# A change to a kernel

A Trainium2 kernel in raw Bass. Each change is traced through the code before it is run; then its result is given, and at the end why.

## The inputs

From the reference program:

~~~python
D_MODEL = 1024
BATCH = 1
SEQ = 1024
DEPTH = 1
PLE_DIM = 256
ATTN_HEADS = 8
ATTN_KV_HEADS = 2
ATTN_HEAD_DIM = 64
ATTN_GROUPS = ATTN_HEADS // ATTN_KV_HEADS
WINDOW = 128
ATTN_BLOCK = 128
ROPE_THETA = 10000.0
DN_HEADS = 4
DN_HEAD_DIM = 128
DN_CONV = 4
DN_CHUNK = 64
D_FF = 4 * D_MODEL
EPS = 1e-6
ATTN_Q = ATTN_HEADS * ATTN_HEAD_DIM
ATTN_KV = ATTN_KV_HEADS * ATTN_HEAD_DIM
DN_W = DN_HEADS * DN_HEAD_DIM
MIX_WIDTH = ATTN_Q + DN_W
SPLIT_SIZES = (ATTN_Q, ATTN_KV, ATTN_KV, DN_W, DN_W, DN_W, DN_W, DN_HEADS, DN_HEADS)
D_IN = sum(SPLIT_SIZES)
CONV_CH = 3 * DN_W
D_MIX = D_MODEL
POOL_WINDOWS = (2, 4, 8, 16)
POOL_GROUPS = len(POOL_WINDOWS)
POOL_CH = 64
POOL_WIDTH = POOL_GROUPS * POOL_CH
MAX_WIN = max(POOL_WINDOWS)
HGRN_WIDTH = D_MIX - POOL_WIDTH
HGRN_HEAD_DIM = 128
HGRN_HEADS = HGRN_WIDTH // HGRN_HEAD_DIM
CHUNK = 64
D_FF_2 = 4 * D_MODEL
RMS_EPS = 1e-5
IN_WIDTH = POOL_WIDTH + 4 * HGRN_WIDTH
_drawn_inputs = setup_inputs
def setup_inputs(seed=0):
    out = dict(first_inputs(seed))
    for name, value in second_inputs(seed + 1).items():
        if name != "x":
            out[name + "_2"] = value
    return out
def setup_inputs(seed=0):
    import zlib
    import numpy as np
    out = dict(_drawn_inputs(seed))
    spreads = {}
    factors = {'norm_mix': 3.431,
     'dn_norm': 5.731,
     'sinks': 64.0,
     'norm_mlp': 8.507,
     'norm_ple': 200.0,
     'p': 6.068,
     'w_ple_gate': 8.0,
     'w_ple_proj': 6.09}
    for name, (base, spread) in spreads.items():
        noise = np.random.default_rng([zlib.crc32(name.encode()), seed]).standard_normal(out[name].shape)
        drawn = base * np.exp(spread * noise) if base else spread * noise
        out[name] = __import__('jax').numpy.asarray(drawn.astype(out[name].dtype))
    for name, factor in factors.items():
        out[name] = (out[name] * factor).astype(out[name].dtype)
    return out
~~~

## The kernel

This version passes the check below. Parts that the changes do not touch are left out, as marked.

~~~python
from contextlib import ExitStack
import numpy as np
import concourse.bass as bass
from concourse import mybir
F32 = mybir.dt.float32
F32R = mybir.dt.float32r
I32 = mybir.dt.int32
ACT = mybir.ActivationFunctionType
ALU = mybir.AluOpType
AX_X = mybir.AxisListType.X
P = 128
SEQ = 1024
D = 1024
KT = D // P
HALF = 512
HD = 64
# ... lines 17 to 23 left out
NPAIR = FF // (2 * P)
DCH = 4
U_ORDER, D_ORDER = (1, 7, 5, 6, 2, 3, 4), (1, 2, 6, 5, 3, 7, 4)
U_STEPS, D_STEPS = 7 * (NPAIR - 1), 28 * DCH
STEPS = U_STEPS + D_STEPS
# ... lines 29 to 34 left out
UNITS_OUT = KT + 1
# ... lines 36 to 44 left out
U_MLP2 = U_WO2 + UNITS_OUT
# ... lines 46 to 48 left out
USES_OUT = 2 * KT - 1
# ... lines 50 to 55 left out
V_MLP2 = V_WO2 + USES_OUT
SM = 32
C_IDENT, C_ONES, C_TRI, C_DECAY, C_SMALL = 0, P, 2 * P, 3 * P, 4 * P
C_ROWS = C_SMALL + 6 * SM
C_POOLT = C_ROWS + 3 + 64
C_POOLW = C_POOLT + 2 * 16
C_EPS = C_POOLW + 2
CONSTS = C_EPS + 6
(G_MIX, G_MLP, G_PLE, G_FIN, G_MIX2, G_MLP2, G_FIN2) = range(0, 7 * KT, KT)
# ... lines 65 to 69 left out
P_SCALE = P_SINK + QH
P_HGN = P_SCALE + 2
PARAMS = P_HGN + HG_H
POOL_STEPS = (10, 24)
E_1, E_128, E_2, E_ONE, E_ZERO = range(5)
def constants():
# ... lines 76 to 106 left out
    half = HD // 2
# ... lines 108 to 113 left out
def build(nc, w_stream, w_up, w_down, x_t, p_t, params, pool_w, consts, att_masks, rope_cos, rope_sin, h_spill, h_ops,
          out_t):
    ctx = ExitStack()
    with ctx:
# ... lines 118 to 126 left out
        res = place("res", [P, KT, SEQ])
        x_at = at[0]
        x_hi = place("x_hi", [P, KT, SEQ], F32R)
        out_sq = place("out_sq", [P, KT, SEQ], F32, x_at)
# ... lines 131 to 139 left out
        r_tok = place("r_tok", [P, SEQ])
        tmp = place("tmp", [P, 2, SEQ])
        cst = place("cst", [P, CONSTS])
        par = place("par", [P, PARAMS])
# ... lines 144 to 155 left out
        mid = ctx.enter_context(nc.psum_tensor("mid", [P, 4, HALF], F32))
# ... lines 157 to 166 left out
        LEFT, RIGHT = slice(0, HALF), slice(HALF, SEQ)
# ... lines 168 to 188 left out
        def added(b, c, q, m):
            return (b * DCH + c) * 40 + 4 * sum(DOWN_ADDS[:q]) + (m + 1) * DOWN_ADDS[q]
# ... lines 191 to 217 left out
        def step_index(c, q, m):
            return U_STEPS + 28 * c + 4 * q + m
# ... lines 220 to 230 left out
        QUARTER = SEQ // 4
        norm_sums, norm_log, norm_rows = mid[:, 1, 0:QUARTER], tmp[:, 1, 0:QUARTER], mid[:, :, 0:QUARTER]
# ... lines 233 to 239 left out
        def factors(n):
            return n + 1 if n < 3 else n - 1
# ... lines 242 to 255 left out
        ones = cst[:, C_ONES:C_ONES + P]
# ... lines 257 to 270 left out
        def later(ap, w, j):
            first = (0, 3 * w, 5 * w)[j]
# ... lines 273 to 292 left out
        def from_banks(first_bank, banks, first, n, rows=slice(0, P)):
# ... lines 294 to 310 left out
        sq_done = sem("sq_done")
        acc_done = sem("acc_done")
        norm_psum = sem("norm_psum")
        ln_done = sem("ln_done")
        r_ready = sem("r_ready")
# ... lines 316 to 351 left out
        def _(sp):
            sp.dma_start(state[:, 0:2, :].rearrange("p a b -> p (a b)"), w_stream[0][:, 0:KT * SM]).then_inc(w_loaded[0], 16)
            sp.dma_start(par[:, :], params).then_inc(params_in, 16)
            for j in range(KT):
                sp.dma_start(res[:, j, :], x_t[:, j, :]).then_inc(x_in[j], 16)
# ... lines 357 to 360 left out
                elif j == 3:
                    sp.dma_start(cst[:, :], consts).then_inc(consts_in, 16)
# ... lines 363 to 370 left out
            def mlp(b, u0, prefetch):
# ... lines 372 to 376 left out
                def load_h(o):
# ... lines 378 to 380 left out
                    if o < 2:
                        sp.wait_ge(s["step_done"], b * STEPS + LAST_PAIR + 1)
                    else:
                        sp.wait_ge(s["h_lo"], (b * 7 * DCH + o - 1) * 4)
# ... lines 385 to 409 left out
                for i in range(1, NPAIR):
                    g = b * STEPS + 7 * (i - 1)
                    if i < NPAIR - 1:
                        sp.wait_ge(s["part_lo"], g + 4)
# ... lines 414 to 416 left out
                        sp.wait_ge(s["part_lo"], g + 5)
                        load_up(i + 1, A12)
                        if i == 1:
                            store_h22(0)
                            store_h11(0)
                            sp.wait_ge(s["part_lo"], g + 7)
# ... lines 423 to 425 left out
                    else:
                        load_h(0)
                        store_rest(i - 1, (2, 7))
                        sp.wait_ge(s["step_done"], g + 3)
# ... lines 430 to 434 left out
                    if 1 < i < NPAIR - 1:
                        sp.wait_ge(s["part_lo"], g + 7)
# ... lines 437 to 439 left out
                sp.wait_ge(s["step_done"], b * STEPS + LAST_PAIR + 6)
# ... lines 441 to 445 left out
                sp.wait_ge(s["part_lo"], b * STEPS + U_STEPS)
                for k, unit in enumerate(prefetch):
                    sp.dma_start(w_raw[:, unit % 2, :], w_stream[unit]).then_inc(w_loaded[unit % 2], 16)
                for c in range(DCH):
                    more = c < DCH - 1
                    def parts_used(q):
                        sp.wait_ge(s["part_lo"], b * STEPS + step_index(c, q, 3) + 1)
# ... lines 453 to 455 left out
                    if more:
                        sp.wait_ge(s["down_sum"], (b * DCH + c + 1) * 16)
# ... lines 458 to 467 left out
                        parts_used(6)
                        load_down(c + 1, A22)
                        load_h(7 * c + 9)
            units(4, U_PROJ)
            mlp(0, U_MLP1, (U_PROJ, U_PROJ + 1))
            units(U_PROJ + 2, UNITS - 1)
# ... lines 474 to 483 stand in the diff
            def split(slot, loaded, started, n):
                pool.wait_ge(w_loaded[slot], loaded)
                pool.wait_ge(unit_started, started)
                nc.gpsimd.tensor_tensor(idle[:, 0:1], idle[:, 1:2], idle[:, 1:2], ALU.add)
                for part in PIECES:
                    ins = nc.gpsimd.tensor_scalar(w_hi[:, slot, part], w_raw[:, slot, part], 1.0, None, ALU.mult)
# ... lines 490 to 496 left out
            def units(first, last):
                with pool.Fori(first // 2, last // 2) as i:
# ... lines 499 to 507 left out
            def mlp(b, u0):
                for g in range(STEPS):
                    if b == 0 and g == PROJ_SPLIT:
                        proj_lo()
                    pool.wait_ge(s["part_hi"], b * STEPS + g + 1)
                    low, high, raw = half_slot(w_lo, u0, g), half_slot(w_hi, u0, g), weight_source(u0, g)
                    for n in range(HALF // P):
                        part = slice(n * P, (n + 1) * P)
                        ins = nc.gpsimd.tensor_tensor(low[:, part], raw[:, part], high[:, part], ALU.subtract)
                    ins.then_inc(s["part_lo"], 1)
            units(2, U_PROJ)
            mlp(0, U_MLP1)
# ... lines 520 to 528 left out
        def _(pe):
            def mm(out, w, x, start, stop):
                return nc.tensor.matmul(out, w, x, start=start, stop=stop)
# ... lines 532 to 594 left out
            def sum_rows(out2, src, sem_out):
                for b in range(2):
                    ins = mm(out2[:, b * HALF:(b + 1) * HALF], ones, src[:, b * HALF:(b + 1) * HALF], True, True)
                ins.then_inc(sem_out, 1)
            def quarter_sums(bank, src, sem_out, first=0):
                for q in range(4):
                    ins = mm(mid[32 * q:32 * q + 32, bank, first:first + QUARTER], ones[:, 0:32],
                             src[:, q * QUARTER:(q + 1) * QUARTER], True, True)
                ins.then_inc(sem_out, 1)
            def quarter_rows(first, src, sem_out):
                for q in range(4):
                    ins = mm(mid[:, q, first:first + QUARTER], ones[32 * q:32 * q + 1, :], src[32 * q:32 * q + 1, 0:QUARTER],
                             True, True)
                ins.then_inc(sem_out, 1)
            def square_sum(n, j, sq):
                pe.wait_ge(sq_done, n * KT + j + 1)
                for q in range(4):
                    ins = mm(norm_sums[32 * q:32 * q + 32, :], ones[:, 0:32], sq[:, q * QUARTER:(q + 1) * QUARTER],
                             j == 0, j == KT - 1)
                ins.then_inc(acc_done, 1)
            def log_rows(n):
                pe.wait_ge(ln_done, factors(n))
                for q in range(4):
                    ins = mm(norm_rows[:, q, :], ones[32 * q:32 * q + 1, :], norm_log[32 * q:32 * q + 1, :], True, True)
                ins.then_inc(norm_psum, 1)
# ... lines 620 to 624 left out
            def high_first(unit, use, t, x_count, full=pair_full):
                if t < KT:
                    pe.wait_ge(hi_done, x_count + t)
                    part_of_product(unit, use, unit % 2, use % 2, [t], KT, 0, P, X_HI, X_LO, passes=(0, 2), full=full, final=1)
                if t >= X_LAG:
                    pe.wait_ge(x_ready, x_count + t - X_LAG)
                    part_of_product(unit, use, unit % 2, use % 2, [t - X_LAG], KT, 0, P, X_HI, X_LO, passes=(1,), full=full,
                                    final=1)
            def proj_with_norm(unit, use, n, squares, x_count, full=pair_full):
                for t in range(KT + X_LAG):
                    high_first(unit, use, t, x_count, full)
                    if t in (1, 4):
                        for j in range(0 if t == 1 else 4, 4 if t == 1 else KT):
# ... lines 638 to 643 stand in the diff
                    whi, wlo = half_slot(w_hi, u0, g), half_slot(w_lo, u0, g)
                    hi, lo = x
                    out = bank(g, v0)
                    cols = [slice(j * P, (j + 1) * P) for j in range(4)]
                    if not lo_last:
                        for j in range(4):
                            if lo_ready is not None:
                                pe.wait_ge(*lo_ready(j))
                            mm(out, whi[:, cols[j]], hi[:, j, :], j == 0, False)
                            mm(out, whi[:, cols[j]], lo[:, j, :], False, False)
                        pe.wait_ge(s["part_lo"], b * STEPS + g + 1)
                        for j in range(4):
                            ins = mm(out, wlo[:, cols[j]], hi[:, j, :], False, j == 3)
                    else:
                        for j in range(4):
                            pe.wait_ge(*hi_ready(j))
                            mm(out, whi[:, cols[j]], hi[:, j, :], j == 0, False)
                        pe.wait_ge(s["part_lo"], b * STEPS + g + 1)
                        for j in range(4):
                            mm(out, wlo[:, cols[j]], hi[:, j, :], False, False)
                        for j in range(4):
                            pe.wait_ge(*lo_ready(j))
                            ins = mm(out, whi[:, cols[j]], lo[:, j, :], False, j == 3)
                    ins.then_inc(s["step_done"], 1)
                proj_with_norm(u0, v0, norm, [mix[:, j, :] for j in OUT_ORDER], split * KT + 1, full=s["up_full"])
                proj(u0 + 1, v0 + 1, u0 + 1, v0 + 1, full=s["up_full"])
                def bank_read(g):
                    old = g - 8
                    if g == 0:
                        pe.wait_ge(r_ready, factor_ready(norm))
# ... lines 674 to 681 left out
                    elif old >= U_STEPS:
                        old -= U_STEPS
                        pe.wait_ge(s["down_add"], added(b, old // 28, old % 28 // 4, old % 4))
                for i in range(1, NPAIR):
                    for k, p in enumerate(U_ORDER):
# ... lines 687 to 692 left out
                for c in range(DCH):
                    for q in range(7):
                        o = 7 * c + q
                        for m in range(4):
                            hi_ready = lo_ready = None
                            lo_last = m == 0 and (c, q) in ((0, 0), (DCH - 1, 6))
                            if m == 0:
                                hi_ready = lambda j: (s["h_hi"], (b * 7 * DCH + o) * 4 + j + 1)
# ... lines 701 to 706 stand in the diff
                if kt == 0:
                    pe.wait_ge(w_split, 1)
                pe.wait_ge(x_in[kt], 16)
                for q in range(4):
                    ins = mm(mid[SM * q:SM * (q + 1), 2, QUARTER:2 * QUARTER], gate_w[:, kt, :],
                             res[:, kt, q * QUARTER:(q + 1) * QUARTER], kt == 0, kt == KT - 1)
# ... lines 713 to 717 left out
            for kt in range(KT + LAG):
# ... lines 719 to 723 left out
                if SUMS <= kt < KT:
                    for j in range(kt if kt > SUMS else 0, kt + 1):
                        square_sum(0, j, mix[:, j, :])
# ... lines 727 to 730 left out
                if kt == KT:
                    log_rows(0)
            pe.wait_ge(evacuated, 1)
            pe.wait_ge(r_ready, 1)
# ... lines 735 to 742 left out
            mm(mid[:, 0, 256:288], tri, small[:, 32:64], True, True).then_inc(s["gcum_psum"], 1)
            att_unit(5)
            att_unit(6)
            def scores(n):
# ... lines 747 to 749 left out
                for j in range(GRP):
                    for kv in range(KVH):
                        rows, bank = slice(kv * HD, kv * HD + HD), 2 * kv + j // 2
# ... lines 753 to 812 left out
            def dn_head(h):
# ... lines 814 to 877 left out
                def block_products(first_bank, banks, first, wanted, n, sem_out):
# ... lines 879 to 919 left out
                for c in range(CH):
                    cs = slice(c * P, (c + 1) * P)
                    if c:
                        pe.wait_ge(s["state_new"], bump(h, CH - 1, c))
                        mm(mid[:, 2, 0:P], A[6][:, cs], state[:, c % 2, :], True, True).then_inc(s["scan_psum"], 1)
# ... lines 925 to 931 left out
                    if c < CH - 1:
                        mm(mid[:, 2, P:2 * P], B[0][:, cs], state[:, 3, :], True, True).then_inc(s["scan_psum"], 1)
# ... lines 934 to 953 left out
            def first_proj(m):
                use, pair = V_PROJ + m, (V_PROJ + m) % 2
                if m == 0:
                    pe.wait_ge(w_split, U_PROJ + 1)
                    pe.wait_ge(s["down_add"], added(0, DCH - 1, 6, 0))
                elif m == 1:
                    pe.wait_ge(s["down_add"], added(0, DCH - 1, 6, 2))
# ... lines 961 to 997 left out
            for t in range(KT + POOL_LAG):
                if t < KT:
                    pe.wait_ge(hi_done, 4 * KT + t + 1)
                    part_of_product(U_POOL, V_POOL, U_POOL % 2, V_POOL % 2, [t], KT, 0, P, X_HI, X_LO, passes=(0, 2),
                                    final=1)
                if t >= POOL_LAG:
                    pe.wait_ge(x_ready, 4 * KT + 1 + t - POOL_LAG)
                    part_of_product(U_POOL, V_POOL, U_POOL % 2, V_POOL % 2, [t - POOL_LAG], KT, 0, P, X_HI, X_LO, passes=(1,),
                                    final=1)
                if t == KT:
                    pe.wait_ge(acc_done, 5 * KT - 4)
                    pe.wait_ge(sq_done, 5 * KT)
                    for n, sources in enumerate(((SUM_H, SQ_H, LAST_SQ[0]), (SUM_HG, SQ_HG, LAST_SQ[1]))):
                        for i, squares in enumerate(sources):
# ... lines 1012 to 1014 left out
                            if i:
                                ins.then_inc(acc_done, 1)
# ... lines 1017 to 1037 left out
            def hg_head(h):
# ... lines 1039 to 1090 left out
                for c in range(CH):
                    for d in range(3):
                        k0, q0 = c * P + d * SM, c * 192 + (0, 96, 160)[d]
                        ins = mm(mid23[SM * d:SM * (d + 1), k0 + SM:(c + 1) * P], HG_K[2][:, k0:k0 + SM],
# ... lines 1095 to 1098 left out
                for c in range(CH - 1):
                    ins = mm(mid01[:, c * P:(c + 1) * P], B[1][:, c * P:(c + 1) * P], B[0][:, c * P:(c + 1) * P],
# ... lines 1101 to 1105 left out
                for c in range(CH):
                    cs = slice(c * P, (c + 1) * P)
                    if c:
                        pe.wait_ge(s["hstate"], bump(h, CH - 1, c))
                        mm(mid23[:, cs], hg_state(h)[:, cs], B[3][:, cs], True, False)
                    ins = mm(mid23[:, cs], B[0][:, cs], B[2][:, cs], c == 0, True)
# ... lines 1112 to 1114 left out
                quarter_sums(0, tmp[:, 0, :], s["hsum_psum"])
                fill(places[4], places[5])
                if last:
                    hg_rows(h)
                    fill(places[5], 48)
            for h in range(HG_H):
# ... lines 1121 to 1130 stand in the diff
            def a(out, in_, func, sem_out, **kw):
                return nc.scalar.activation(out, in_, func, **kw).then_inc(sem_out, 1)
            def norm_ln(n, e):
                act.wait_ge(acc_done, (n + 1) * KT)
                a(norm_log, norm_sums, ACT.Ln, ln_done, scale=1.0 / D, bias=eps(e))
            def norm_exp(n):
                act.wait_ge(norm_psum, factors(n))
                a(r_tok.rearrange("p (q t) -> p q t", q=4), norm_rows, ACT.Exp, r_ready, scale=-0.5)
            def gain_hi(gain, j):
                a(x_hi[:, j, :], res[:, j, :], ACT.Identity, hi_done, scale=par[:, gain + j:gain + j + 1])
            nc.scalar.preload_act_table_set("natural_log_exp_and_others")
            act.wait_ge(params_in, 16)
            for j in range(KT):
# ... lines 1144 to 1148 left out
                a(mix[:, j, :], res[:, j, :], ACT.Square, sq_done)
            act.wait_ge(consts_in, 16)
            norm_ln(0, E_1)
            norm_exp(0)
# ... lines 1153 to 1164 left out
            a(small[:, 128:160], small[:, 128:160], ACT.Exp, s["gate_act"], scale=-1.0)
            act.wait_ge(s["gate_act"], 1)
            a(small[:, 128:160], small[:, 128:160], ACT.Ln, s["gate_act"], bias=eps(E_ONE))
            a(stat[:, 0:DN_H], par[:, P_ALOG:P_ALOG + DN_H], ACT.Exp, s["gate_act"])
# ... lines 1169 to 1234 left out
            def dn_head(h):
# ... lines 1236 to 1247 left out
                for n in range(2):
                    a(sums[n], mid[:, 3, n * QUARTER:(n + 1) * QUARTER], ACT.Ln, s["dn_act"], scale=(float(P), 1.0)[n],
                      bias=eps((E_128, E_1)[n]))
# ... lines 1251 to 1283 left out
                for d in (0, 2):
                    rows = slice(SM * d, SM * (d + 1))
# ... lines 1286 to 1309 left out
            def mlp(b, u0, v0, n, e, gain, before, halfway, next_weights, ending):
                g0 = b * STEPS
                def t_base(p):
                    for j in range(4):
                        dst, half = (h_out[4 + j], RIGHT) if p == 7 else (h_out[j], LEFT)
# ... lines 1315 to 1319 left out
                def part_hi(g):
# ... lines 1321 to 1326 left out
                    else:
# ... lines 1328 to 1330 left out
                        else:
                            act.wait_ge(s["down_sum"], 16 * (b * DCH + c) + {2: 3 * m + 3, 3: 3 * m + 1, 4: 13 + m, 5: 3 * m + 2}[q])
# ... lines 1333 to 1336 left out
                    else:
                        act.wait_ge(s["step_done"], g0 + slot_user(g) + 1)
# ... lines 1339 to 1347 left out
                def h_hi(o, j):
                    c, q = divmod(o, 7)
                    act.wait_ge(h_raw_in[o % 2], 16 * (b * 7 * DCH // 2 + o // 2 + 1))
                    used = {0: (c - 1, 5), 1: (c - 1, 4), 2: (c - 1, 6), 3: (c, 0), 4: (c, 1), 5: (c, 3), 6: (c, 2)}[q]
                    last = step_index(*used, 3) if used[0] >= 0 else LAST_PAIR + {0: 1, 1: 4, 2: 3}[q]
                    act.wait_ge(s["step_done"], g0 + last + 1)
# ... lines 1354 to 1356 left out
                norm_ln(n, e)
                t_hi(7)
                norm_exp(n)
# ... lines 1360 to 1367 left out
                for g in range(STEPS):
                    i, k = 1 + g // 7, g % 7
                    if g < U_STEPS and k == 0:
                        act.wait_ge(s["step_done"], g0 + g + 1)
# ... lines 1372 to 1374 left out
                    for ahead in {0: (), U_STEPS + 2: (), U_STEPS + 3: (3, 4), U_STEPS + 5: (), U_STEPS + 6: (3, 4)}.get(g, (4,)):
                        if g + ahead < STEPS:
# ... lines 1377 to 1386 left out
                    if g >= U_STEPS - 1 and g < STEPS - 1:
                        for o, j in down_pieces(g + 1 - U_STEPS):
                            h_hi(o, j)
                    if g == step_index(1, 0, 0):
                        before()
                    elif g in (step_index(2, 0, 0), step_index(2, 3, 0)):
# ... lines 1393 to 1399 stand in the diff
                            act.wait_ge(s["u2_added"], 12 * (b + 1))
                            act.wait_ge(s["h_lo"], (b + 1) * 28 * DCH)
                        if m == 4:
                            act.wait_ge(s["part_lo"], g0 + STEPS)
                            act.wait_ge(s["step_done"], g0 + step_index(DCH - 1, 4, 3) + 1)
                        ending(m)
# ... lines 1406 to 1414 left out
            def proj_hi(n):
                slot = (U_PROJ + n) % 2
                act.wait_ge(w_loaded[slot], (U_PROJ // 2 + 1) * 16)
                if n == 0:
                    act.wait_ge(s["step_done"], U_STEPS)
                    a(PROJ_HI, w_raw[:, slot, :].rearrange("p (n j) -> p n j", n=2), ACT.Copy, w_hi_done)
                    return
                act.wait_ge(s["step_done"], STEPS)
                act.wait_ge(s["part_lo"], STEPS)
                a(w_hi[:, slot, :], w_raw[:, slot, :], ACT.Copy, w_hi_done)
            def ple_square(j):
                if j >= 4:
                    gain_hi(G_PLE, j)
                a(PLE_SQ[j], res[:, j, :], ACT.Square, sq_done)
            mlp(0, U_MLP1, V_MLP1, 1, E_1, G_MLP, load_p, p_hi, proj_hi, ple_square)
# ... lines 1430 to 1432 left out
            norm_ln(2, E_1)
            norm_exp(2)
            def two_squares(m):
                act.wait_ge(res_done, m + 1)
                if 1 <= m < KT - 1:
                    act.wait_ge(acc_done, 3 * KT + 2 * m)
# ... lines 1439 to 1441 left out
                act.dma_start(h_spill[:, m, :], res[:, m, :]).then_inc(spilled, 16)
# ... lines 1443 to 1462 left out
            act.wait_ge(acc_done, 5 * KT - 2)
# ... lines 1464 to 1489 left out
            def hg_head(h):
# ... lines 1491 to 1540 left out
                for d in range(3):
                    tokens = slice(SM * (d + 1), P)
# ... lines 1543 to 1551 left out
                a(tmp[:, 0, :], mid23, ACT.Square, s["ho_act"])
                sums = tmp[:, 0, 0:QUARTER]
                act.wait_ge(s["hsum_psum"], bump(h, 2, 1))
                a(sums, mid[:, 0, 0:QUARTER], ACT.Ln, s["ho_act"], scale=1.0 / P, bias=eps(E_2))
                act.wait_ge(s["ho_act"], bump(h, 3, 2))
                a(sums, sums, ACT.Exp, s["ho_act"], scale=-0.5)
            hg_decay(0)
            for j in range(2):
                act.wait_ge(s["pool_psum"], j + 1)
                a(mix[:, j, :], mid01 if j == 0 else mid23, ACT.Copy, s["pool_out"],
                  scale=par[:, P_SCALE + j:P_SCALE + j + 1])
            hg_key(0)
# ... lines 1564 to 1573 stand in the diff
                return nc.vector.tensor_tensor(out, a, b, op).then_inc(sem_out, 1)
            def gain_lo(gain, j, n):
                dve.wait_ge(hi_done, n + 1)
                nc.vector.scalar_tensor_tensor(x_lo[:, j, :], res[:, j, :], par[:, gain + j:gain + j + 1],
                                               x_hi[:, j, :], ALU.mult, ALU.subtract).then_inc(x_ready, 1)
            def take(use, parity, dst):
                dve.wait_ge(pair_full, use + 1)
                tt(dst, pairs[:, parity % 2, :], r_tok[:, :], ALU.mult, evacuated)
# ... lines 1582 to 1584 left out
            nc.vector.tensor_scalar(LESS_SINK, par[:, P_SINK:P_SINK + QH], -1.0, None, ALU.mult).then_inc(s["stat_set"], 1)
# ... lines 1586 to 1588 left out
            tt(gate_w, gate_w, along(par[:, G_MIX:G_MIX + KT], SM), ALU.mult, w_split)
# ... lines 1590 to 1611 left out
            dve.wait_ge(r_ready, 1)
            dve.wait_ge(pair_full, 1)
            for q in range(4):
                rows, tokens = slice(SM * q, SM * (q + 1)), slice(q * QUARTER, (q + 1) * QUARTER)
# ... lines 1616 to 1738 left out
            def dn_head(h):
# ... lines 1740 to 1787 left out
                def scale(k):
# ... lines 1789 to 1858 left out
                for d in range(2):
                    rows = slice(SM * d, SM * (d + 1))
# ... lines 1861 to 1875 left out
                for c in range(CH):
                    cs = slice(c * P, (c + 1) * P)
# ... lines 1878 to 1903 left out
            def residual_out(v_out, n, gain, split, res7, reloads):
                dve.wait_ge(x_in[KT - 1], 16 * reloads)
                for pos, m in enumerate(OUT_ORDER):
                    dve.wait_ge(pair_full, v_out + KT + pos)
                    tt(res[:, m, :], res7 if m == KT - 1 else mix[:, m, :], pairs[:, (v_out + KT - 1 + pos) % 2, :],
                       ALU.add, evacuated)
                    if pos == KT - 2:
# ... lines 1911 to 1916 stand in the diff
                    n = b * 16 + 4 * T_ORDER.index(p)
                    for j in range(4):
                        g1, g2 = par[:, gain + j:gain + j + 1], par[:, gain + 4 + j:gain + 5 + j]
                        if p in (7, 5):
                            dve.wait_ge(s["t_base"], b * 8 + 4 * T_ORDER.index(p) + j + 1)
                        elif p == 6:
# ... lines 1923 to 1926 left out
                        out, src, g, less = {7: (h_out[4 + j], res[:, 4 + j, RIGHT], g2, h_out[4 + j]),
                                             5: (h_out[j], res[:, j, RIGHT], g1, h_out[j]),
                                             6: (h_out[4 + j], res[:, 4 + j, RIGHT], g2, h_out[j]),
                                             4: (h_out[4 + j], res[:, 4 + j, LEFT], g2, h_out[4 + j])}[p]
# ... lines 1931 to 1937 left out
                def up_sum(i, k):
                    n = quads + i - 1
                    if k == 0:
                        dve.wait_ge(quad_in[A11], up_loaded(b, i))
                        dve.wait_ge(quad_in[A21], up_loaded(b, i))
                        if i > 1:
                            dve.wait_ge(s["part_lo"], g0 + 7 * (i - 2) + 6)
# ... lines 1945 to 1948 left out
                    elif k == 2:
                        dve.wait_ge(s["part_lo"], g0 + 7 * (i - 1) + 1)
                        dve.wait_ge(s["up_sum"], 4 * n + 2)
                        tt(up_raw(u0, A11), up_raw(u0, A21), up_raw(u0, A11), ALU.subtract, s["up_sum"])
                    else:
                        dve.wait_ge(quad_in[A12], up_loaded(b, i))
                        dve.wait_ge(s["part_lo"], g0 + 7 * (i - 1) + 2)
# ... lines 1956 to 1975 left out
                def up_step(i, k):
                    n, g = 7 * (quads + i - 1), 7 * (i - 1)
                    if k >= 3:
                        dve.wait_ge(s["step_done"], g0 + g + k + 1)
# ... lines 1980 to 2019 left out
                def h_lo(o, j):
                    q = o % 7
                    dve.wait_ge(s["h_hi"], (b * 7 * DCH + o) * 4 + j + 1)
                    tt(DOWN_X[q][1][:, j, :], H_RAW[o % 2][:, j, :], DOWN_X[q][0][:, j, :], ALU.subtract, s["h_lo"])
                def down_sums(c, m):
                    n = (b * DCH + c) * 16 + 3 * m
                    w11, w21, w22, s1 = W_RAW[A11][:, m, :], W_RAW[A21][:, m, :], W_RAW[A22][:, m, :], S1_DOWN[:, m, :]
                    if m == 0:
                        for z in (A11, A21, A22):
                            dve.wait_ge(quad_in[z], down_loaded(b, c))
                        dve.wait_ge(s["step_done"], g0 + U_STEPS)
                    if c:
                        dve.wait_ge(s["part_lo"], g0 + step_index(c - 1, 3, m) + 1)
                    tt(s1, w21, w22, ALU.add, s["down_sum"])
                    tt(w21, w11, w21, ALU.subtract, s["down_sum"])
                    dve.wait_ge(s["part_lo"], g0 + step_index(c, 0, m) + 1)
                    dve.wait_ge(s["down_sum"], n + 1)
                    tt(w11, s1, w11, ALU.subtract, s["down_sum"])
                def down_sum4(c, m):
                    n = (b * DCH + c) * 16
                    dve.wait_ge(s["part_lo"], g0 + step_index(c, 1, m) + 1)
# ... lines 2041 to 2043 left out
                    tt(res[:, tile_, half], res[:, tile_, half], quad[m], ALU.add, s["u2_added"])
                def down_step(c, q, m):
# ... lines 2046 to 2049 left out
                    dve.wait_ge(s["step_done"], g0 + g + 1)
                    if q in (1, 4, 6):
                        dve.wait_ge(s["down_add"], added(b, c, q - 1, m))
                    if last and q >= 4:
                        dve.wait_ge(s["u2_added"], b * 12 + (2 * m + 1, 8 + m + 1, 2 * m + 2)[q - 4])
                    if q == 0 and c == 0:
                        dve.wait_ge(s["up_h"], (b + 1) * NPAIR * 4 - (2, 0, 1, 3)[m])
                        nc.vector.tensor_copy(quad[m], bank(g, v0)).then_inc(s["down_add"], 1)
# ... lines 2058 to 2061 left out
                    elif q in (3, 4):
                        add(c12, s["down_add"])
                    elif q in (5, 6):
                        add(c21, s["down_add"])
                    if q in (3, 5):
                        add(c22, s["down_add"])
                    if last and q == 3:
                        dve.wait_ge(s["down_add"], added(b, c, q, m))
                        add_u2(m, m, RIGHT)
                        add_u2(m, 4 + m, LEFT)
                    elif last and q == 4:
                        add_u2(m, 4 + m, RIGHT)
                def first_y(k):
                    n, half, dst = ((1, RIGHT, H22), (0, LEFT, H11), (0, RIGHT, H12), (1, LEFT, H21))[k]
                    relu_r(0, k, pairs[:, (v0 + n) % 2, half], dst)
# ... lines 2077 to 2086 left out
                dve.wait_ge(r_ready, factor_ready(norm))
# ... lines 2088 to 2096 left out
                for g in range(U_STEPS):
                    up_step(1 + g // 7, g % 7)
                    if g in range(LAST_PAIR + 2, LAST_PAIR + 6):
                        h_lo(0, g - LAST_PAIR - 2)
                    if g == U_STEPS - 1:
                        for o, j in down_pieces(0):
# ... lines 2103 to 2108 stand in the diff
                    elif d == 1:
                        h_last_sum(NPAIR - 1)
                    if d < D_STEPS - 1:
                        for o, j in down_pieces(d + 1):
                            h_lo(o, j)
                    if 3 <= d % 28 <= 6:
# ... lines 2115 to 2126 left out
            mlp(0, U_MLP1, V_MLP1, 1, G_MLP, p_lo)
            dve.wait_ge(s["part_lo"], STEPS)
            for m in range(KT):
                if m >= 1:
                    ple_lo(m - 1)
                if m >= 4:
                    dve.wait_ge(acc_done, 2 * KT + m - 3)
# ... lines 2134 to 2136 left out
            dve.wait_ge(r_ready, 3)
            def two_adds(m):
                for n, (total, sq) in enumerate(((SUM_H, SQ_H), (SUM_HG, SQ_HG))):
                    k = 3 * KT + 2 * m + n
                    dve.wait_ge(sq_done, k + 1)
                    if m == 0:
                        nc.vector.tensor_copy(total, sq).then_inc(acc_done, 1)
                    else:
                        dve.wait_ge(acc_done, k)
                        tt(total, total, sq, ALU.add, acc_done)
            def gain12_lo(tiles_):
                for j in tiles_:
# ... lines 2149 to 2169 left out
            dve.wait_ge(acc_done, 5 * KT)
# ... lines 2171 to 2173 left out
            dve.wait_ge(r_ready, 4)
# ... lines 2175 to 2182 left out
            for j in range(2):
                dve.wait_ge(evacuated, V_POOL + j + 1)
                src = B[j]
                for n in range(2 + 2 * j):
                    w = 1 << n
                    last = n == 1 + 2 * j
                    rows = hi_ if last else slice(0, P)
                    dst = B[2 + n]
                    steps[0] += 1
                    nc.vector.tensor_copy(dst[rows, 0:w], src[rows, 0:w]).then_inc(s["pool_step"], 1)
# ... lines 2193 to 2231 left out
            def hg_head(h):
# ... lines 2233 to 2350 left out
                for c in range(1, CH - 1):
                    cs, ns = slice(c * P, (c + 1) * P), slice((c + 1) * P, (c + 2) * P)
# ... lines 2353 to 2367 left out
                    for m in range(5, KT):
                        residual(m)
                    partials(4, 5, 6)
            hg_prologue(0)
            for h in range(HG_H):
                hg_head(h)
# ... lines 2374 to 2383 stand in the diff
        return a.reshape(-1, P, a.shape[-1]).transpose(1, 0, 2)
    def unit(w, cols):
        return tiles(w[:, cols]).reshape(P, 1024)
    def span(start, n=P):
        return np.arange(start, start + n)
    units = []
    w = x["w_in"][0]
    head_pairs = [np.concatenate([span(j * HD, HD), span((GRP + j) * HD, HD)]) for j in range(GRP)]
    gates = np.zeros((P, D), w.dtype)
# ... lines 2393 to 2398 left out
    rows = np.concatenate(head_pairs + [span(512, 512)])
    def out_units(w):
        return [unit(w, span(P * m)) for m in range(KT)] + [w[(KT - 1) * P:]]
    units += out_units(x["w_o"][0][rows])
    ups, downs = [], []
    def mlp_units(up, down):
        hid = FF // P
        ups.append(np.stack([unit(up, span(P * t)) for t in range(2, hid)]))
        w = down.reshape(DCH, 4, 2, P, 2, 4, P)
        downs.append(np.stack([np.stack([w[c, :, k, :, m].transpose(1, 2, 0, 3).reshape(P, 2048)
                                         for m in range(2) for k in range(2)]) for c in range(DCH)]))
# ... lines 2410 to 2421 left out
    for col, name in ((G_MIX, "norm_mix"), (G_MLP, "norm_mlp"), (G_PLE, "norm_ple"), (G_FIN, "norm_final"),
                      (G_MIX2, "norm_mix_g_2"), (G_MLP2, "norm_mlp_g_2"), (G_FIN2, "final_norm_g_2")):
# ... lines 2424 to 2454 left out
    aps = {k: nc.dram_tensor(k, v.shape, F32, kind="ExternalInput").ap() for k, v in arrays.items()}
    aps["h_spill"] = nc.dram_tensor("h_spill", (P, KT + 1, SEQ), F32, kind="Internal").ap()
    aps["h_ops"] = nc.dram_tensor("h_ops", (7, P, NPAIR, HALF), F32, kind="Internal").ap()
    aps["out_t"] = nc.dram_tensor("out_t", (P, KT, SEQ), F32, kind="ExternalOutput").ap()
# ... lines 2459 to 2467 left out
~~~

## The check

Each version is built for the chip and then run in the instruction-level simulator with its race detector on. The run must end, and the outputs must be finite and agree with the reference within bounds. A version can fail by a data race, a semaphore race, a deadlock, NaN or inf, wrong values, a read of memory that it has not written, or a refusal by the build. The simulator fills memory that was never written with NaN and refuses most reads of bytes that still belong to an earlier tile. The race detector takes semaphore waits and drains, with what follows from them, as order. Queue order serves between TensorE's matmuls and transposes, except in the row-tile case below; on another engine it does not order a compute instruction's write after an earlier compute instruction's read, whatever the distance. It also counts as data races, when nothing orders them, two engines on one PSUM bank and 32-partition quadrant, reads included; two matmuls from different row tiles of one tiling mode into one bank and quadrant; and two Pool instructions in which different Q7 cores both read or both write the same 16 partitions, the cores being counted from each operand's start partition. A wait on an engine's compute instruction covers its earlier compute instructions. Most reads of SBUF or PSUM bytes last written under another tensor's name are refused, padding included.

## Change 1, to the kernel above

~~~diff
--- before.py
+++ after.py
@@ -474,10 +474,11 @@
             sp.wait_ge(w_split, UNITS - 2)
             sp.dma_start(w_raw[:, 0, :], w_stream[UNITS - 1]).then_inc(w_loaded[0], 16)
             mlp(1, U_MLP2, ())
-            for j in range(KT):
-                sp.wait_ge(s["out_ready"], j + 1)
-                sp.dma_start(out_t[:, j, :], res[:, j, :]).then_inc(s["out_stored"], 16)
-            sp.wait_ge(s["out_stored"], 16 * KT)
+            for n, half in enumerate((RIGHT, LEFT)):
+                for j in range(KT):
+                    sp.wait_ge(s["out_ready"], n * KT + j + 1)
+                    sp.dma_start(out_t[:, j, half], res[:, j, half]).then_inc(s["out_stored"], 16)
+            sp.wait_ge(s["out_stored"], 16 * 2 * KT)
         @block.gpsimd
         def _(pool):
             PIECES = [slice(n * QUARTER, (n + 1) * QUARTER) for n in range(4)]
@@ -638,6 +639,18 @@
                             square_sum(n, j, squares[j])
                     elif t == KT - 1:
                         log_rows(n)
+            def out_sums(first, tiles_, n):
+                for j in tiles_:
+                    pe.wait_ge(sq_done, 6 * KT + (j + 1 if j < 4 else 4 * n + j + 1))
+                    for q in (first, first + 1):
+                        ins = mm(norm_sums[32 * q:32 * q + 32, :], ones[:, 0:32], out_sq[:, j, q * QUARTER:(q + 1) * QUARTER],
+                                 j == 0, j == KT - 1)
+                ins.then_inc(acc_done, 1)
+            def out_rows(first, n):
+                pe.wait_ge(ln_done, factors(6) + n)
+                for q in (first, first + 1):
+                    ins = mm(norm_rows[:, q, :], ones[32 * q:32 * q + 1, :], norm_log[32 * q:32 * q + 1, :], True, True)
+                ins.then_inc(norm_psum, 1)
             def mlp(b, u0, v0, norm, split):
                 def step(g, x, hi_ready, lo_ready, lo_last=False):
                     pe.wait_ge(s["part_hi"], b * STEPS + g + 1)
@@ -701,6 +714,10 @@
                                 lo_ready = lambda j: (s["h_lo"], (b * 7 * DCH + o) * 4 + j + 1)
                             bank_read(step_index(c, q, m))
                             step(step_index(c, q, m), DOWN_X[q], hi_ready, lo_ready, lo_last)
+                            if b and (c, q, m) == (DCH - 1, 6, 1):
+                                out_sums(2, (0, 1, 2, 3, 4, 5, 6, 7), 0)
+                            elif b and (c, q, m) == (DCH - 1, 6, 2):
+                                out_rows(2, 0)
             def att_unit(n):
                 proj(n, n, n, n + 1)
             def gate_tile(kt):
@@ -1121,10 +1138,9 @@
                 hg_head(h)
             output_rest(U_WO2, V_WO2, 5 * KT + 1)
             mlp(1, U_MLP2, V_MLP2, 5, 6)
-            pe.wait_ge(s["down_add"], added(1, DCH - 1, 5, 0))
-            for j in range(KT):
-                square_sum(6, j, out_sq[:, j, :])
-            log_rows(6)
+            out_sums(0, (0, 1, 2, 3, 4, 5, 6, 7), 1)
+            pe.wait_ge(s["down_add"], added(1, DCH - 1, 6, 3))
+            out_rows(0, 1)
         @block.scalar
         def _(act):
             n_sq = [0]
@@ -1393,7 +1409,9 @@
                         halfway(int(g == step_index(2, 3, 0)))
                     elif g in (PROJ_SPLIT - 4, STEPS - 1):
                         next_weights(int(g == STEPS - 1))
-                    if g >= step_index(DCH - 1, 5, 0):
+                    if b and g >= step_index(DCH - 1, 5, 0):
+                        ending(g)
+                    elif g >= step_index(DCH - 1, 5, 0):
                         m = g - step_index(DCH - 1, 5, 0)
                         act.wait_ge(s["down_add"], added(b, DCH - 1, 4 if m < 4 else 6, m % 4))
                         if m == 0:
@@ -1564,10 +1582,48 @@
             for h in range(HG_H):
                 hg_head(h)
             split_last(5, V_WO2, "hg_o_step", 2 * HG_H + 1, G_MLP2)
-            mlp(1, U_MLP2, V_MLP2, 5, E_2, G_MLP2, lambda: None, lambda n: None, lambda n: None,
-                lambda j: a(out_sq[:, j, :], res[:, j, :], ACT.Square, sq_done))
-            norm_ln(6, E_2)
-            norm_exp(6)
+            def out_square(j, half):
+                a(out_sq[:, j, half], res[:, j, half], ACT.Square, sq_done)
+            def out_log(n):
+                rows = slice(64, P) if n == 0 else slice(0, 64)
+                act.wait_ge(acc_done, 6 * KT + n + 1)
+                a(norm_log[rows, :], norm_sums[rows, :], ACT.Ln, ln_done, scale=1.0 / D,
+                  bias=cst[rows, C_EPS + E_2:C_EPS + E_2 + 1])
+            def out_r(n):
+                half, banks = ((RIGHT, slice(2, 4)), (LEFT, slice(0, 2)))[n]
+                act.wait_ge(norm_psum, factors(6) + n)
+                a(r_tok[:, half].rearrange("p (q t) -> p q t", q=2), norm_rows[:, banks, :], ACT.Exp, r_ready, scale=-0.5)
+            def out_norm(g):
+                def final(q, m):
+                    act.wait_ge(s["down_add"], added(1, DCH - 1, q, m))
+                m = g - step_index(DCH - 1, 5, 0)
+                if m == 0:
+                    act.wait_ge(s["u2_added"], 24)
+                    act.wait_ge(s["h_lo"], 2 * 28 * DCH)
+                if m < 4:
+                    final(4, m)
+                    out_square(m, slice(0, SEQ))
+                elif m == 4:
+                    act.wait_ge(s["part_lo"], STEPS + step_index(DCH - 1, 5, 3) + 1)
+                    for k in range(4):
+                        final(5, k)
+                        out_square(4 + k, RIGHT)
+                elif m == 5:
+                    act.wait_ge(s["step_done"], STEPS + step_index(DCH - 1, 4, 3) + 1)
+                    for k in range(2):
+                        final(6, k)
+                        out_square(4 + k, LEFT)
+                    out_log(0)
+                elif m == 6:
+                    out_r(0)
+                    final(6, 2)
+                    out_square(6, LEFT)
+                else:
+                    final(6, 3)
+                    out_square(7, LEFT)
+            mlp(1, U_MLP2, V_MLP2, 5, E_2, G_MLP2, lambda: None, lambda n: None, lambda n: None, out_norm)
+            out_log(1)
+            out_r(1)
         @block.vector
         def _(dve):
             def tt(out, a, b, op, sem_out):
@@ -1911,6 +1967,9 @@
                         gain_lo(gain, 0, split * KT)
                 for j in range(1, KT):
                     gain_lo(gain, j, split * KT + j)
+            def out_half(j, half):
+                nc.vector.scalar_tensor_tensor(res[:, j, half], res[:, j, half], par[:, G_FIN2 + j:G_FIN2 + j + 1],
+                                               r_tok[:, half], ALU.mult, ALU.mult).then_inc(s["out_ready"], 1)
             def mlp(b, u0, v0, norm, gain, p_lo):
                 g0, quads = b * STEPS, b * (NPAIR - 1)
                 def t_sums(p):
@@ -2103,6 +2162,10 @@
                             h_lo(o, j)
                 for d in range(D_STEPS):
                     c, q, m = d // 28, d % 28 // 4, d % 4
+                    if b and d == D_STEPS - 1:
+                        dve.wait_ge(r_ready, 6)
+                        for j in range(3):
+                            out_half(j, RIGHT)
                     down_step(c, q, m)
                     if d == 0:
                         h_sums(NPAIR - 1)
@@ -2374,10 +2437,11 @@
             dve.wait_ge(normed, KT)
             residual_out(V_WO2, 5, G_MLP2, 6, HG_RES7, 3)
             mlp(1, U_MLP2, V_MLP2, 5, G_MLP2, lambda n: None)
-            dve.wait_ge(r_ready, 6)
+            for j in range(3, KT):
+                out_half(j, RIGHT)
+            dve.wait_ge(r_ready, 7)
             for j in range(KT):
-                nc.vector.scalar_tensor_tensor(res[:, j, :], res[:, j, :], par[:, G_FIN2 + j:G_FIN2 + j + 1], r_tok[:, :],
-                                               ALU.mult, ALU.mult).then_inc(s["out_ready"], 1)
+                out_half(j, LEFT)
 def program(inputs, bacc):
     x = {k: np.asarray(v) for k, v in inputs.items()}
     def tiles(a):
~~~

### Trace

1. Hunks in order.
- SP: the output goes out in 16 half-tile DMAs, RIGHT then LEFT. `out_ready` reaches 16 and `out_stored` 256.
- PE helpers: `out_sums` writes two quadrants of `mid` bank 1. `out_rows` writes two `mid` banks.
- PE `mlp`: `out_sums(2,…,0)` follows step (3,6,1), and `out_rows(2,0)` follows (3,6,2).
- PE tail: the left half. The `down_add` wait for (5,0) goes, and one for (6,3) comes before the rows.
- ACT loop: `ending(g)` for b = 1.
- ACT: `out_square`, `out_log`, `out_r`, `out_norm`, touching `out_sq`, `norm_log`, `r_tok`.
- DVE: `out_half`, three right halves before the last `down_step`, the rest after.

2. Numbers. NPAIR = 4096/256 = 16, U_STEPS = 105, STEPS = 217. Step (3,4,0) is 205, (3,5,0) is 209, (3,6,0) is 213, and the last is 216. `old = g - 8` shows eight banks in rotation. The body of `bank` is left out. The removed wait on (5,0) before writing `mid` bank 1 fits 209 mod 8 = 1. `first_proj` waits for (6,0) = 213 (residue 5) for one pair and (6,2) = 215 (residue 7) for the other. So residues 0 to 3 fit `mid`, and the last users of `mid` banks 1, 2, 3, 0 are 209, 210, 211, 216.

3. Square counts. ACT issues four full tiles (49 to 52), four right halves (53 to 56), then left halves 57, 58, 59, 60. Right sums wait 49…56, since j = 4 gives 48+5 = 53. Left sums wait 49…52, then 48+4+5 = 57 up to 60. Every read of `out_sq` has its square behind it.

4. Other counts. `acc_done` gets one per `out_sums`: 49, 50; `out_log` waits 48+n+1. `factors(6)` is 5, so `ln_done` and `norm_psum` go 5, 6. The old final wait on `r_ready` was 6; now the two exps give 6 and 7, as DVE waits. All agree.

5. Does the wait of DVE before its last step deadlock? `r_ready` 6 needs `out_r(0)` at ACT g = 215, which needs `out_rows(2,0)`, issued after PE step 215. That needs `out_log(0)`, which needs (6,1) evacuated and `acc_done` 49. `out_sums(2)` needs square 56, issued at ACT g = 213 after `final(5,3)`. `out_log(0)` follows `final(6,0)` and `final(6,1)`, whose PE steps 213 and 214 precede `out_sums(2)`. PE 215 needs bank user 207 evacuated. Its weight high part is issued ahead, `(4,)`, at ACT g = 211. None of these needs DVE d = 111. The chain ends.

6. Is bank 1 free when `out_sums(2)` writes tile 0? The first matmul waits only for square 49. The last user 209 is read by DVE in `down_step(3,5,0)`, d = 104. `bank_read(214)` covers only 206. The square itself follows `final(4,0)`, `u2_added` 24 (d = 103), and `h_lo` ≥ 224, the last low part. DVE issues that after `down_step(d)` from `down_pieces(d + 1)`, and `down_pieces` is left out. ACT waits for it at g = 209, having issued pieces only up to index 105, so the last index is at most 105. If it is 105, the last `h_lo` follows d = 104 and the stated rule that a wait covers earlier instructions of that engine orders the evacuation. If it is smaller, the write at j = 0 is unordered with that read. The `lo_last` treatment of (3,6) suggests late pieces for o = 27, but does not settle it. This remains the open risk.

7. Do the row banks collide? `out_rows(2,0)` writes banks 2 and 3, users 210 and 211. It follows `ln_done` 5, which follows `final(6,1)`. Users 215 and 216 sit on residues 7 and 0. `out_rows(0,1)` writes banks 0 and 1 after `added(1, DCH - 1, 6, 3)` and after both logs. Closed by those waits. The row tiles at partitions 0, 32, 64, 96 each have their own bank.

8. Bank 1 is shared by PE sums in quadrants 0 and 1 and ACT's `out_log(0)` in quadrants 2 and 3. The Trainium skill's PSUM page keeps collisions and the `first_mm` clear to bank × quadrant, so the two halves neither collide nor clear each other. `out_r(0)` reads banks 2 and 3, away from `out_sums(0)` and from step 216.

9. May `out_sq` tiles 4 to 7 be overwritten earlier? The old code waited `part_lo` for all steps and `step_done` of (4,3). For right halves, `final(5,0)` depends on `step_done` of (5,0), so PE is past (4,3). `part_lo` is now only through (5,3), so Pool may still be reading the raw A22 used by q = 6. Left halves follow `final(6,k)`, whose PE step waited for that Pool part. Whether right halves overlay A22 depends on left-out placement. The split wait looks fitted to a layout, and no printed line shows an overlap.

10. `norm_log` and `r_tok` written before the last steps: the up phase's `r_tok` readers on DVE precede `u2_added` 24. `quad` is last read by `add_u2` at q = 4, also before it. The placement of other down-phase scratch is left out.

11. DVE right halves. Tiles 0 to 2 RIGHT are final after (4,m), and tiles 4+k RIGHT after (5,k). Step (6,3) touches tile 7 LEFT. ACT's reads of all right halves precede `r_ready` 6, and ACT had waited for the DVE writes, so both hazards are ordered. The left halves wait for `r_ready` 7. SP waits for each `out_ready` count in DVE's issue order, and 16 DMAs × 16 = 256 matches the final wait.

12. Operands: ACT reads 64 partitions starting at 0 or 64 with a bias of the same rows. `r_tok[:, half]` is viewed as 2 × 256 against banks 2:4 or 0:2, so the shapes match. Right is tokens 512 to 1023 = quarters 2 and 3, so values are unchanged.

13. Weighing: counts, order and values close. The riskiest new access is the first `out_sums(2)` matmul into bank 1, closed by `act.wait_ge(s["h_lo"], 2 * 28 * DCH)` if the last low part follows d = 104. Next is `out_sq` RIGHT against Pool's q = 6 reads. No printed line makes either fail, so a pass is forecast; a data race is the alternative.

Verdict before the run: it passes the check (chance of passing: 64 in 100).

### Result

The version failed with a data race.

~~~text
PsumBankConflict: PSUM bank conflict (core 0): PE WRITE(mid) and the earlier DVE READ(mid) both use PSUM bank 5, partitions 64-95, and nothing orders them: the earlier instruction is DVE instruction #2407 and engine PE is only synchronized with DVE instructions through #2405.
Prior Instruction I-26787 : DVE TensorTensor out=[dt.float32@res_49_set+4608:[[8192, 128], [1, 512]]] in=[dt.float32@res_49_set+4608:[[8192, 128], [1, 512]], dt.float32@mid_set+512:[[2048, 128], [1, 512]]] op=AluOpType.add  update:S[down_add]++1
Current Instruction I-17896 :  PE Matmult wait:S[sq_done]>=49 out=[dt.float32@mid_set+131584:[[2048, 32], [1, 256]]] in=[dt.float32@out_sq_51_set+512:[[8192, 128], [1, 256]], dt.float32@cst_61_set+128:[[811, 128], [1, 32]]] start_tensor_calc=True stop_tensor_calc=False tile_size=(128, 32) tile_position=(0, 64) 
~~~

## Trying a fix

Step 6 found it: DVE #2407 reads `mid_set+512`, bank 1, in `down_step(3,5,0)`, while the square-49 chain reaches only #2405. The first `out_sums(2,…)` matmul needs the removed `down_add` wait for (5,0) before it; waiting there also covers the later left-half sums.

~~~diff
--- before.py
+++ after.py
@@ -716,4 +716,5 @@
                             step(step_index(c, q, m), DOWN_X[q], hi_ready, lo_ready, lo_last)
                             if b and (c, q, m) == (DCH - 1, 6, 1):
+                                pe.wait_ge(s["down_add"], added(1, DCH - 1, 5, 0))
                                 out_sums(2, (0, 1, 2, 3, 4, 5, 6, 7), 0)
                             elif b and (c, q, m) == (DCH - 1, 6, 2):
~~~

The wait counts both DVE additions of (5,0), so #2407 is ordered before bank 1 is written. Step 209 and d = 104 need nothing from PE after step 214, so no deadlock arises, and no count changes. `out_rows(2,0)` is already covered through `final(6,1)`. The remaining risk is step 9's: right halves of `out_sq` tiles 4 to 7 against Pool's q = 6 reads, or other left-out placements. Chance of passing: 82 in 100.

The patched version passed the check.

The run confirms that the added wait orders the reported pair and brings no deadlock; the patched version was not run on a chip. It cures the fault. The first right-half sum now waits for the evacuation of step (3,5,0). The values of `DOWN_ADDS` are left out, so that `added(1, DCH - 1, 5, 0)` counts both additions rests on the run, not on a printed line. The wait could also stand at the top of `out_sums`. That `out_rows(2,0)` needs no further wait fits the pass, but no run tested it alone.

## Why change 1 failed

The deciding rule is the check's bank and quadrant rule, and the Trainium skill's PSUM page agrees: TensorE writing while VectorE reads one bank and quadrant at once raises `PSUM_COLLISION`, and the read mostly returns wrong data. Before the change the deleted wait stood ahead of all the sums. An early `start` matmul would also overwrite an unread product. A chip is harmed whenever the overlap occurs; how often was not tested.

The trace in hindsight. Step 6 reached the exact pair, then kept it as "the open risk", and step 13 named `act.wait_ge(s["h_lo"], 2 * 28 * DCH)` as the closing line on the condition that the last low part follows d = 104. That condition was never established, and the message refutes it: step 13's statement that the order closes is false, and so is its forecast of a pass.

The printed code leaned the other way. The deleted `pe.wait_ge` named exactly `added(1, DCH - 1, 5, 0)`, while the passing ACT code already had a wait for all `h_lo` before the first square. In `h_hi`, the pieces for q = 6 wait for step (3,2,3), index 200, so that wait does not hold them until d = 104. Square 49 itself asks for `final(4, 0)`, and the first square to ask for (5,0) is 53, used at j = 4, too late for j = 0.

Step 9's doubt about `out_sq` RIGHT over Pool's reads concerns lines the patched version keeps, and that version passes the check. The other counts stand on recount.

To carry over. When a change moves matmuls earlier and deletes the wait that freed their PSUM bank, find for the first matmul, not a later one, a wait that covers the last read of that bank; an incidental wait serves only if its increment is shown to follow that read.
